# A change to a kernel

A Trainium2 kernel in raw Bass. Each change is traced through the code before it is run; then its result is given, and at the end why.

## The inputs

From the reference program:

~~~python
D_MODEL = 1024
BATCH = 1
SEQ = 256
DEPTH = 2
EXPAND = 2
MIX_W = EXPAND * D_MODEL
A_W = MIX_W // 2
B_W = MIX_W - A_W
POOL_WINDOWS = (2, 4, 8, 16)
POOL_GROUPS = len(POOL_WINDOWS)
POOL_CH = A_W // POOL_GROUPS
CONV_K = 31
IN0_W = A_W + 2 * B_W + MIX_W
HEAD_DIM = 64
N_HEADS = D_MODEL // HEAD_DIM
ATT_W = N_HEADS * HEAD_DIM
IN1_W = 4 * ATT_W
MOBA_BLOCK = 256
MOBA_TOPK = 3
Q_CHUNK = 32
N_EVEN = (DEPTH + 1) // 2
N_ODD = DEPTH // 2
EPS = 1e-6
kernel_name = "hybrid_pool_conformer_moba_block"
_drawn_inputs = setup_inputs
def setup_inputs(seed: int = 0) -> dict:
    key = jax.random.key(seed)
    ks = jax.random.split(key, 20)
    f32 = jnp.float32
    nrm = lambda k, shape, scale: jax.random.normal(k, shape, f32) * scale
    return {
        "x": nrm(ks[0], (BATCH, SEQ, D_MODEL), 1.0),
        "norm0_g": 1.0 + nrm(ks[1], (N_EVEN, D_MODEL), 0.05),
        "w_in0": nrm(ks[2], (N_EVEN, D_MODEL, IN0_W), D_MODEL ** -0.5),
        "pool_w": nrm(ks[3], (N_EVEN, POOL_GROUPS, POOL_CH, POOL_CH), POOL_CH ** -0.5),
        "pool_scale": 1.0 + nrm(ks[4], (N_EVEN, A_W), 0.1),
        "conv_w": nrm(ks[5], (N_EVEN, CONV_K, B_W), CONV_K ** -0.5),
        "conv_b": nrm(ks[6], (N_EVEN, B_W), 0.02),
        "cnorm_g": 1.0 + nrm(ks[7], (N_EVEN, B_W), 0.05),
        "cnorm_b": nrm(ks[8], (N_EVEN, B_W), 0.02),
        "w_out0": nrm(ks[9], (N_EVEN, MIX_W, D_MODEL), 0.5 * MIX_W ** -0.5),
        "norm1_g": 1.0 + nrm(ks[10], (N_ODD, D_MODEL), 0.05),
        "w_in1": nrm(ks[11], (N_ODD, D_MODEL, IN1_W), D_MODEL ** -0.5),
        "q_norm_g": 1.0 + nrm(ks[12], (N_ODD, HEAD_DIM), 0.05),
        "k_norm_g": 1.0 + nrm(ks[13], (N_ODD, HEAD_DIM), 0.05),
        "w_out1": nrm(ks[14], (N_ODD, ATT_W, D_MODEL), 0.5 * ATT_W ** -0.5),
    }
def setup_inputs(seed=0):
    import zlib
    import numpy as np
    out = dict(_drawn_inputs(seed))
    spreads = {}
    factors = {'norm0_g': 3.293,
     'pool_scale': 3.115,
     'conv_b': 8.0,
     'cnorm_g': 7.703,
     'cnorm_b': 8.0,
     'norm1_g': 6.1,
     'q_norm_g': 8.0,
     'k_norm_g': 8.0}
    for name, (base, spread) in spreads.items():
        noise = np.random.default_rng([zlib.crc32(name.encode()), seed]).standard_normal(out[name].shape)
        drawn = base * np.exp(spread * noise) if base else spread * noise
        out[name] = __import__('jax').numpy.asarray(drawn.astype(out[name].dtype))
    for name, factor in factors.items():
        out[name] = (out[name] * factor).astype(out[name].dtype)
    return out
~~~

## The kernel

This version passes the check below. Parts that the changes do not touch are left out, as marked.

~~~python
from contextlib import ExitStack
import concourse.bass as bass
from concourse import mybir
F32 = mybir.dt.float32
F32R = mybir.dt.float32r
ALU = mybir.AluOpType
ACT = mybir.ActivationFunctionType
AX_X = mybir.AxisListType.X
P = 128
S = 256
D = 1024
KD = D // P
TT = S // P
HEADS, DH = 16, 64
TAPS = 31
PAD = TAPS - 1
EPS = 1e-6
UNIT = 2048
UC = UNIT // KD
WINDOWS = (2, 4, 8, 16)
APAD = 16
FAR = 1.0e30
BG = [2 * i for i in range(4)]
BV = [2 * i + 1 for i in range(4)]
A = [8 + g for g in range(4)]
# ... lines 26 to 28 left out
OA = [21 + i for i in range(4)]
OB = [25 + i for i in range(4)]
Z1 = [29 + i for i in range(4)]
# ... lines 32 to 39 left out
G0, PS, CB, CG, CBETA, G1 = (8 * i for i in range(6))
GQ, GK = 48, 49
CW = 50
NV = CW + KD * TAPS
# ... lines 44 to 52 left out
S_AT = [6 * i + 2 for i in range(4)]
T_AT = [6 * i + 10 for i in range(4)]
# ... lines 55 to 60 stand in the diff
            return ctx.enter_context(nc.sbuf_tensor(name, shape, dt))
        def sem(name):
            return ctx.enter_context(nc.semaphore(name))
        raw = sb("raw", [P, RAW, UNIT])
        w_hi = sb("w_hi", [P, CUT, UNIT], F32R)
        w_lo = sb("w_lo", [P, CUT, UNIT], F32R)
        X = sb("X", [P, KD, S])
        H = sb("H", [P, KD, S])
        h_hi = sb("h_hi", [P, KD, S], F32R)
        h_lo = sb("h_lo", [P, KD, S], F32R)
        ya_hi = sb("ya_hi", [P, KD, S], F32R)
        ya_lo = sb("ya_lo", [P, KD, S], F32R)
        yb_hi = sb("yb_hi", [P, KD, S], F32R)
        yb_lo = sb("yb_lo", [P, KD, S], F32R)
        SQ = sb("SQ", [P, 2, 2 * S])
        root = sb("root", [P, S])
        rinv = sb("rinv", [P, S])
        V_ = sb("params", [P, NV])
# ... lines 79 to 84 stand in the diff
        scratch = sb("scratch", [P, 12800])
        at = 0
# ... lines 87 to 91 left out
        U = part(KD * (PAD + S)).rearrange("p (c t) -> p c t", c=KD)
        V = part(KD * S).rearrange("p (c t) -> p c t", c=KD)
        SZ = part(2 * KD * S).rearrange("p (c t) -> p c t", c=2 * KD)
        YP = part(KD * S).rearrange("p (c t) -> p c t", c=KD)
        SG = part(2 * S)
        AP = part(2 * (APAD + S)).rearrange("p (c t) -> p c t", c=2)
        W1 = part(2 * (APAD + S)).rearrange("p (c t) -> p c t", c=2)
# ... lines 99 to 104 stand in the diff
        kT = part(4 * S).rearrange("p (b c t) -> p b c t", b=2, c=2)
        vv = part(4 * S).rearrange("p (b t c) -> p b t c", b=2, t=2)
# ... lines 107 to 112 left out
        ss = part(2 * 8).rearrange("p (b c) -> p b c", b=2)
        sr = part(2 * 8).rearrange("p (b c) -> p b c", b=2)
        si = part(2 * 8).rearrange("p (b c) -> p b c", b=2)
        nmax = part(2 * 2).rearrange("p (b c) -> p b c", b=2)
        den = part(2 * 2).rearrange("p (b c) -> p b c", b=2)
        rden = part(2 * 2).rearrange("p (b c) -> p b c", b=2)
# ... lines 119 to 125 stand in the diff
        unit_done = sem("unit_done")
        sq_ready, sq_used = sem("sq_ready"), sem("sq_used")
# ... lines 128 to 133 stand in the diff
        sz_ready, yp_ready = sem("sz_ready"), sem("yp_ready")
        ya_ready, yahi_ready, yalo_ready = sem("ya_ready"), sem("yahi_ready"), sem("yalo_ready")
        tap = sem("tap")
        mean_sum, centred, normed, swished = sem("mean_sum"), sem("centred"), sem("normed"), sem("swished")
        yb_ready, ybhi_ready, yblo_ready = sem("yb_ready"), sem("ybhi_ready"), sem("yblo_ready")
        bank_closed, x_updated = sem("bank_closed"), sem("x_updated")
        sz1_ready = sem("sz1_ready")
        qk_sq, qk_ss, qk_sr, qk_si, qk_normed = (
            sem("qk_sq"), sem("qk_ss"), sem("qk_sr"), sem("qk_si"), sem("qk_normed"))
        qk_turned, qk_out, v_out = sem("qk_turned"), sem("qk_out"), sem("v_out")
        scored, neg_ready, exped, rden_ready, prob_ready = (
            sem("scored"), sem("neg_ready"), sem("exped"), sem("rden_ready"), sem("prob_ready"))
        p_turned, p_out, pv_done, oz_ready, ozhi_ready, ozlo_ready = (
            sem("p_turned"), sem("p_out"), sem("pv_done"), sem("oz_ready"), sem("ozhi_ready"), sem("ozlo_ready"))
        block = ctx.enter_context(nc.Block())
        def column(c, n=1):
            return V_[:, c:c + n]
        def halves(t, slot, half):
# ... lines 152 to 158 stand in the diff
                    if m in NATIVE:
                        sp.wait_ge(unit_done, m + 1)
# ... lines 161 to 168 stand in the diff
                sp.wait_ge(x_updated, 4 + m + 1)
                sp.dma_start(out[:, 2 * m:2 * m + 2, :], X[:, 2 * m:2 * m + 2, :]).then_inc(stored, 16)
            sp.wait_ge(stored, 64)
        @block.gpsimd
# ... lines 173 to 185 stand in the diff
                if n >= NU or n in NATIVE:
                    return
                s = cut_index(n)
                act.wait_ge(raw_in[n % RAW], 16 * (n // RAW + 1))
                if s >= CUT:
                    act.wait_ge(unit_done, CUTS[s - CUT] + 1)
                for half in range(2):
                    nc.scalar.copy(halves(w_hi, s % CUT, half), halves(raw, n % RAW, half)).then_inc(hi_cut, 1)
            def square(group, m, source):
                if m >= 2:
                    act.wait_ge(sq_used, 3 * group + m - 1)
                elif m == 1 and group >= 1:
                    act.wait_ge(rms_sum, group)
# ... lines 199 to 226 stand in the diff
                    act.wait_ge(ya_ready, i + 1)
                    nc.scalar.copy(ya_hi[:, 2 * i:2 * i + 2, :], SZ[:, 2 * i:2 * i + 2, :]).then_inc(yahi_ready, 1)
                if n in BG:
                    i = n // 2
                    act.wait_ge(unit_done, n + 1)
                    if i >= 1:
                        act.wait_ge(u_ready, i)
                    nc.scalar.activation(SG[:, :], bank[n % 4][:, :], ACT.Sigmoid).then_inc(sig_ready, 1)
                if n in A:
# ... lines 236 to 242 stand in the diff
                                   bank[n % 4][:, :].rearrange("p (c t) -> p c t", c=2)).then_inc(a_ready, 1)
                if n in ZB or n in ZA:
                    i = n - ZB[0] if n in ZB else n - ZA[0]
                    c = (KD if n in ZB else 0) + 2 * i
                    act.wait_ge(unit_done, n + 1)
                    nc.scalar.activation(SZ[:, c:c + 2, :], bank[n % 4][:, :].rearrange("p (c t) -> p c t", c=2),
                                         ACT.Silu).then_inc(sz_ready, 1)
                if n in ZB:
# ... lines 251 to 256 stand in the diff
                    for e in range(KD):
                        nc.scalar.mul(YP[:, e, :], bank[4 + e // 2][:, S * (e % 2):S * (e % 2) + S],
                                      column(PS + e)).then_inc(yp_ready, 1)
            cut_hi(OA[0] + 3)
# ... lines 261 to 282 stand in the diff
                    if h >= 2 and t == 0:
                        act.wait_ge(p_turned, h - 1)
                    nc.scalar.activation(prob[:, h % 2, a:b], neg[:, h % 2, a:b], ACT.Exp, scale=-1.0,
                                         bias=nmax[:, h % 2, t:t + 1],
                                         accum_out=den[:, h % 2, t:t + 1]).then_inc(exped, 1)
            def head_turn_out(h):
# ... lines 289 to 291 left out
                nc.scalar.copy(pT[:, h % 2, :], TR[:, 0:384]).then_inc(p_out, 1)
            def heads_hi(pair):
                act.wait_ge(oz_ready, pair + 1)
                nc.scalar.copy(ya_hi[:, pair, :], oz[:, pair % 2, :]).then_inc(ozhi_ready, 1)
            def attention_step(j, s):
# ... lines 297 to 302 left out
                        head_turn_out(4 * (j - 1) + i)
                if 0 <= j < 4 and s == V_AT[1] + 2:
# ... lines 305 to 324 stand in the diff
                if isq:
                    act.wait_ge(qs_set, 1)
                for c in range(2):
                    nc.scalar.mul((qT if isq else kT)[:, j % 2, c, :], TR[:, c * S:c * S + S],
                                  qscale[:, 2 * j + c:2 * j + c + 1] if isq else column(GK)).then_inc(qk_out, 1)
            for j in range(4):
                for u, n in enumerate((KU[j], QU[j], VU[j])):
                    for step in range(8):
                        s = 8 * u + step
                        attention_step(j - 1, s)
                        if step == 2:
                            cut_hi(n + 2)
                        if s == KT_AT:
                            qk_turn_out(j, 0)
# ... lines 339 to 345 stand in the diff
                            act.wait_ge(pv_done, 4 * (j - 1))
                        nc.scalar.copy(vv[:, j % 2, :, :], bank[n % 4][:, :].rearrange("p (t c) -> p t c", t=2)
                                       ).then_inc(v_out, 1)
            for s in range(STEPS + 10):
                attention_step(3 if s < STEPS else 4, s % STEPS)
                if s == 2:
                    cut_hi(O1[0] + 2)
                if s == 10:
                    cut_hi(O1[0] + 3)
        @block.vector
        def _(dve):
            def cut_lo(n):
                if n >= NU or n in NATIVE:
                    return
                s = cut_index(n)
                for half in range(2):
# ... lines 362 to 386 stand in the diff
                src = AP
                count = sum(lv + 2 for lv in range(g))
                for lv in range(g + 1):
                    shift = 1 << lv
                    lo = APAD if lv == g else 2 * shift
                    dst = (W1, W2)[lv % 2]
                    if lv:
                        dve.wait_ge(win, count + lv)
                    nc.vector.tensor_tensor(dst[:, :, lo:APAD + S], src[:, :, lo:APAD + S],
                                            src[:, :, lo - shift:APAD + S - shift], ALU.add).then_inc(win, 1)
# ... lines 397 to 399 left out
                inv = C_[:, IC + 15 * g:IC + 15 * g + F].unsqueeze(1).to_broadcast([P, 2, F])
                nc.vector.scalar_tensor_tensor(YP[:, 2 * g:2 * g + 2, F:S], src[:, :, APAD + F:APAD + S], 1.0 / width,
                                               AP[:, :, APAD + F:APAD + S], ALU.mult, ALU.subtract)
                if g == 0:
                    dve.wait_ge(const_in, 16)
                nc.vector.tensor_tensor(FX[:, :, 0:F], src[:, :, APAD:APAD + F], inv, ALU.mult).then_inc(win, 1)
                dve.wait_ge(win, count + g + 2)
                nc.vector.tensor_tensor(YP[:, 2 * g:2 * g + 2, 0:F], FX[:, :, 0:F], AP[:, :, APAD:APAD + F],
                                        ALU.subtract).then_inc(pooled, 1)
            done = 0
# ... lines 410 to 442 stand in the diff
                    g = m - ZB[0]
                    dve.wait_ge(phi_ready, g + 1)
                    nc.vector.tensor_tensor(yb_lo[:, 2 * g:2 * g + 2, :], YP[:, 2 * g:2 * g + 2, :],
                                            yb_hi[:, 2 * g:2 * g + 2, :].bitcast(F32), ALU.subtract).then_inc(plo_ready, 1)
                if m in ZA:
                    i = m - ZA[0]
                    dve.wait_ge(sz_ready, 4 + i + 1)
                    dve.wait_ge(yp_ready, 2 * i + 2)
                    nc.vector.tensor_tensor(SZ[:, 2 * i:2 * i + 2, :], SZ[:, 2 * i:2 * i + 2, :],
                                            YP[:, 2 * i:2 * i + 2, :], ALU.mult).then_inc(ya_ready, 1)
                taps(TAPS_PER_SLOT, (m + 1) // 2)
                if m in ZA:
                    dve.wait_ge(yahi_ready, i + 1)
# ... lines 456 to 475 stand in the diff
                    dve.wait_ge(swished, 2 * m + 2)
                    nc.vector.tensor_tensor(SZ[:, KD + 2 * m:KD + 2 * m + 2, :], SZ[:, KD + 2 * m:KD + 2 * m + 2, :],
                                            V[:, 2 * m:2 * m + 2, :], ALU.mult).then_inc(yb_ready, 1)
                if m >= 1:
# ... lines 480 to 486 stand in the diff
                    dve.wait_ge(bank_closed, 3 * layer + m + 1)
                else:
                    dve.wait_ge(unit_done, (Z1[0], NU)[layer])
# ... lines 490 to 498 stand in the diff
                if h >= 2:
                    dve.wait_ge(exped, 2 * h - 2)
                for t, (a, b) in enumerate(((0, 128), (128, 384))):
                    nc.vector.tensor_tensor_reduce(neg[:, h % 2, a:b], dist[:, a:b], SC[h % 2][:, a:b], slope, 3.0e38,
                                                   ALU.add, ALU.min,
                                                   nmax[:, h % 2, t:t + 1]).then_inc(neg_ready, 1)
            def head_scale(h):
                dve.wait_ge(exped, 2 * h + 2)
                nc.vector.reciprocal(rden[:, h % 2, :], den[:, h % 2, :]).then_inc(rden_ready, 1)
# ... lines 508 to 523 left out
            def attention_step(j, s):
# ... lines 525 to 533 left out
                if j >= 1 and s == V_AT[3] + 1 - STEPS:
# ... lines 535 to 551 stand in the diff
                nc.vector.tensor_tensor(qn[:, isq, :, :].rearrange("p t (h d) -> p (t h) d", d=DH), src,
                                        si[:, isq, :].unsqueeze(2).to_broadcast([P, 8, DH]),
                                        ALU.mult).then_inc(qk_normed, 1)
            for j in range(4):
                for u, n in enumerate((KU[j], QU[j], VU[j])):
                    for step in range(8):
                        attention_step(j - 1, 8 * u + step)
                        if step == 2:
                            cut_lo(n + 2)
# ... lines 561 to 571 left out
        def _(pe):
            def product(dst, stationary, moving, start, stop):
                (wh, wl), (ah, al) = stationary, moving
                nc.tensor.matmul(dst, wh, ah, start=start, stop=False, skip_group_check=True)
                nc.tensor.matmul(dst, wh, al, start=False, stop=False, skip_group_check=True)
                return nc.tensor.matmul(dst, wl, ah, start=False, stop=stop, skip_group_check=True)
# ... lines 578 to 582 left out
                    pe.wait_ge(lo_cut, 2 * cut_index(n) + half + 1)
# ... lines 584 to 594 stand in the diff
                    dst = bank[n % 4][:, c * S:c * S + S]
                    start, stop = k == 0 and c == 0, k == KD - 1
# ... lines 597 to 603 stand in the diff
                if k % 4 == 0:
                    arrived(n, k // 4)
                _, (wh, wl) = piece(n, k * UC, (k + 1) * UC)
                for t in range(TT):
                    ah, al = h_hi[:, k, t * P:t * P + P], h_lo[:, k, t * P:t * P + P]
                    last = product(bank[n % 4][:, t * UC:t * UC + UC], (ah, al), (wh, wl),
                                   k == 0 and t == 0, k == KD - 1)
                if k == KD - 1:
                    last.then_inc(unit_done, 1)
            def out_product(n, kt, m, y, tile, acc, start, stop):
                a = kt * D + m * P
                wr, wp = piece(n, a, a + P)
                y_hi, y_lo = y
# ... lines 617 to 640 stand in the diff
                    arrived(n, g // 2)
# ... lines 642 to 647 stand in the diff
                        wr, wp = piece(n, a, a + P)
                        last = product(bank[4 + g][:, e * S:e * S + S], wp,
                                       (yb_hi[:, 2 * g + ct, :], yb_lo[:, 2 * g + ct, :]), ct == 0 and e == 0, ct == 1)
            last.then_inc(unit_done, 1)
            for n in ZA:
# ... lines 653 to 659 stand in the diff
                for kt in range(2):
                    arrived(n, kt)
# ... lines 662 to 673 stand in the diff
                for kt in range(2):
                    arrived(n, kt)
# ... lines 676 to 682 stand in the diff
                for m in range(KD):
                    for u, n in enumerate(units):
                        for kt in range(2):
                            last = out_product(n, kt, m, y, first_tile + 2 * u + kt, acc, False, u == len(units) - 1 and kt == 1)
                        if m == KD - 1 and u == 0 and len(units) == 2:
# ... lines 688 to 701 stand in the diff
                for c in range(2):
                    for t in range(TT):
                        last = nc.tensor.transpose(TR[:, c * S + t * P:c * S + t * P + P],
                                                   qn[:, isq, t, c * P:c * P + P], ident)
                last.then_inc(qk_turned, 1)
# ... lines 707 to 720 left out
            def head_turn(h):
                pe.wait_ge(prob_ready, 2 * h + 2)
                turn_bank_free()
                for i, (a, b) in enumerate(((0, 0), (128, 128), (256, 256))):
                    last = nc.tensor.transpose(TR[:, a:a + P], prob[:, h % 2, b:b + P], ident)
# ... lines 726 to 773 left out
            for i in range(3):
                n = O1[i]
                for kt in range(2):
                    pe.wait_ge(ozlo_ready, 2 * i + kt + 1)
                    arrived(n, kt)
                    for m in range(KD):
# ... lines 780 to 782 left out
                        last = out_product(n, kt, m, (ya_hi, ya_lo), 2 * i + kt, 0, i == 0 and kt == 0, False)
# ... lines 784 to 788 left out
def kernel(x, norm0_g, w_in0, pool_w, pool_scale, conv_w, conv_b, cnorm_g, cnorm_b, w_out0,
# ... lines 790 to 793 left out
    def tiles(v):
# ... lines 795 to 799 left out
    units = []
# ... lines 801 to 811 left out
    taps = np.asarray(conv_w)[0].reshape(TAPS, KD, P).transpose(2, 1, 0).reshape(P, KD * TAPS)
    twice = [np.concatenate([np.asarray(g)[0]] * 2)[:, None] for g in (q_norm_g, k_norm_g)]
    vec = np.concatenate([tiles(norm0_g), tiles(pool_scale), tiles(conv_b), tiles(cnorm_g), tiles(cnorm_b),
# ... lines 815 to 834 left out
~~~

## The check

Each version is built for the chip and then run in the instruction-level simulator with its race detector on. The run must end, and the outputs must be finite and agree with the reference within bounds. A version can fail by a data race, a semaphore race, a deadlock, NaN or inf, wrong values, a read of memory that it has not written, or a refusal by the build. The simulator fills memory that was never written with NaN and refuses most reads of bytes that still belong to an earlier tile. The race detector takes semaphore waits and drains, with what follows from them, as order. Queue order serves between TensorE's matmuls and transposes, except in the row-tile case below; on another engine it does not order a compute instruction's write after an earlier compute instruction's read, whatever the distance. It also counts as data races, when nothing orders them, two engines on one PSUM bank and 32-partition quadrant, reads included; two matmuls from different row tiles of one tiling mode into one bank and quadrant; and two Pool instructions in which different Q7 cores both read or both write the same 16 partitions, the cores being counted from each operand's start partition. A wait on an engine's compute instruction covers its earlier compute instructions. Most reads of SBUF or PSUM bytes last written under another tensor's name are refused, padding included.

## Change 1, to the kernel above

~~~diff
--- before.py
+++ after.py
@@ -55,6 +55,11 @@
 V_AT = [6 * i + 13 for i in range(4)]
 KT_AT, QT_AT = 12, 20
 TAPS_PER_SLOT = 11
+CONV_GROUPS = ((0, 1), (2, 3), (4, 5, 6))
+CONV_PE = 7
+CONV_CUT = 16
+CONV_ORDER = [(c, k) for group in CONV_GROUPS for k in range(TAPS) for c in group]
+EARLY = (BG[0], BV[0]), (Z1[0], Z1[1])
 def hybrid_trunk(nc, xT, w, vec, const, out):
     with ExitStack() as ctx:
         def sb(name, shape, dt=F32):
@@ -79,6 +84,7 @@
         C_ = sb("consts", [P, NC])
         ones = sb("ones", [P, P])
         eps = sb("eps", [P, 1])
+        mhalf = sb("mhalf", [P, 8])
         qscale = sb("qscale", [P, KD])
         ident = C_[:, IDN:IDN + P]
         dist = C_[:, DIST:DIST + 384]
@@ -99,6 +105,7 @@
         W2 = part(2 * (APAD + S)).rearrange("p (c t) -> p c t", c=2)
         FX = part(2 * 15).rearrange("p (c t) -> p c t", c=2)
         assert at <= 12800
+        diag = SZ[:, 0:KD, :].rearrange("p c t -> p (c t)").rearrange("p (k m) -> p k m", m=P)
         at = 0
         SZ1 = part(KD * S).rearrange("p (c t) -> p c t", c=KD)
         qT = part(4 * S).rearrange("p (b c t) -> p b c t", b=2, c=2)
@@ -119,7 +126,8 @@
         assert at <= 12800
         bank = [ctx.enter_context(nc.psum_tensor(f"bank{i}", [P, 512], F32)) for i in range(8)]
         TR, SC, PV = bank[4], (bank[5], bank[6]), bank[7]
-        x_in, vec_in, const_in, stored = sem("x_in"), sem("vec_in"), sem("const_in"), sem("stored")
+        x_in = [sem(f"x_in{i}") for i in range(2)]
+        vec_in, const_in, stored = sem("vec_in"), sem("const_in"), sem("stored")
         raw_in = [sem(f"raw_in{i}") for i in range(RAW)]
         ones_set, pads_set, qs_set = sem("ones_set"), sem("pads_set"), sem("qs_set")
         hi_cut, lo_cut = sem("hi_cut"), sem("lo_cut")
@@ -128,6 +136,8 @@
         rms_sum = sem("rms_sum")
         root_ready, rinv_ready = sem("root_ready"), sem("rinv_ready")
         h_ready, hhi_ready, hlo_ready = sem("h_ready"), sem("hhi_ready"), sem("hlo_ready")
+        late = sem("late")
+        diag_ready, conv_done, conv_out = sem("diag_ready"), sem("conv_done"), sem("conv_out")
         sig_ready, u_ready = sem("sig_ready"), sem("u_ready")
         a_ready, win, pooled, phi_ready, plo_ready = (
             sem("a_ready"), sem("win"), sem("pooled"), sem("phi_ready"), sem("plo_ready"))
@@ -152,7 +162,8 @@
             return t[:, slot, half * (UNIT // 2):(half + 1) * (UNIT // 2)]
         @block.sync
         def _(sp):
-            sp.dma_start(X[:, :, :], xT).then_inc(x_in, 16)
+            for i in range(2):
+                sp.dma_start(X[:, 4 * i:4 * i + 4, :], xT[:, 4 * i:4 * i + 4, :]).then_inc(x_in[i], 16)
             for n in range(NU):
                 m = n - RAW
                 if m >= 0:
@@ -161,8 +172,6 @@
                     else:
                         sp.wait_ge(lo_cut, 2 * cut_index(m) + 2)
                 sp.dma_start(raw[:, n % RAW, :], w[n, :, :]).then_inc(raw_in[n % RAW], 16)
-                if n == 0:
-                    sp.dma_start(V_[:, :], vec).then_inc(vec_in, 16)
                 if n == 3:
                     sp.dma_start(C_[:, :], const).then_inc(const_in, 16)
             for m in range(4):
@@ -173,13 +182,27 @@
         def _(pool):
             nc.gpsimd.memset(ones[:, :], 1.0 / D).then_inc(ones_set, 1)
             nc.gpsimd.memset(eps[:, :], EPS).then_inc(ones_set, 1)
+            nc.gpsimd.memset(mhalf[:, :], -0.5).then_inc(pads_set, 1)
             nc.gpsimd.memset(U[:, :, 0:PAD], 0.0).then_inc(pads_set, 1)
             nc.gpsimd.memset(AP[:, :, 0:APAD], 0.0).then_inc(pads_set, 1)
             pool.wait_ge(vec_in, 16)
             pool.wait_ge(const_in, 16)
-            pool.wait_ge(pads_set, 2)
+            pool.wait_ge(pads_set, 3)
             nc.gpsimd.tensor_tensor(qscale[:, :], C_[:, QSC:QSC + KD], column(GQ).to_broadcast([P, KD]),
                                     ALU.mult).then_inc(qs_set, 1)
+            for a, b in ((0, CONV_CUT), (CONV_CUT, TAPS)):
+                pool.wait_ge(qs_set, 1)
+                if a:
+                    pool.wait_ge(conv_done, 1)
+                w0 = CW + TAPS * CONV_PE
+                nc.gpsimd.tensor_tensor(diag[:, 0:b - a, :], ident.unsqueeze(1).to_broadcast([P, b - a, P]),
+                                        V_[:, w0 + a:w0 + b].unsqueeze(2).to_broadcast([P, b - a, P]),
+                                        ALU.mult).then_inc(diag_ready, 1)
+            for r in range(8):
+                pool.wait_ge(qk_ss, r + 1)
+                nc.gpsimd.tensor_scalar(sr[:, r % 2, :], ss[:, r % 2, :], EPS, None, ALU.add).then_inc(qk_sr, 1)
+                pool.wait_ge(qk_sr, r + 1)
+                nc.gpsimd.tensor_tensor(si[:, r % 2, :], sr[:, r % 2, :], mhalf[:, :], ALU.pow).then_inc(qk_si, 1)
         @block.scalar
         def _(act):
             def cut_hi(n):
@@ -199,28 +222,30 @@
                 elif group >= 1:
                     act.wait_ge(sq_used, 3 * group)
                 nc.scalar.activation(SQ[:, m % 2, :], source[:, 2 * m:2 * m + 2, :], ACT.Square).then_inc(sq_ready, 1)
-            def rms_squares(group, layer):
-                for m in range(4):
-                    if layer == 0:
-                        if m == 0:
-                            act.wait_ge(x_in, 16)
-                    else:
-                        act.wait_ge(x_updated, m + 1)
-                    square(group, m, X)
             def take_root(source, n):
                 act.wait_ge(rms_sum, n)
                 nc.scalar.activation(root[:, :], source[:, 0:S], ACT.Sqrt, bias=eps[:, 0:1]).then_inc(root_ready, 1)
-            def cut_h(layer):
-                for k in range(KD):
-                    act.wait_ge(h_ready, KD * layer + k + 1)
-                    nc.scalar.copy(h_hi[:, k, :], H[:, k, :]).then_inc(hhi_ready, 1)
+            def high_h(step, m):
+                act.wait_ge(h_ready, 4 * step + m + 1)
+                to = h_hi if step % 2 else ya_hi
+                nc.scalar.copy(to[:, 2 * m:2 * m + 2, :], H[:, 2 * m:2 * m + 2, :]).then_inc(hhi_ready, 1)
+            def late_gate(layer, i, dst, func, done):
+                act.wait_ge(late, 2 * layer + i + 1)
+                nc.scalar.activation(dst, dst, func).then_inc(done, 1)
+            act.dma_start(V_[:, :], vec).then_inc(vec_in, 16)
+            for m in range(4):
+                high_h(0, m)
+            for m in range(4):
+                square(0, m, X)
+            cut_hi(0)
+            cut_hi(1)
             act.wait_ge(ones_set, 2)
-            rms_squares(0, 0)
             take_root(bank[4], 1)
-            cut_hi(0)
-            cut_h(0)
-            cut_hi(1)
-            for n in range(OA[0] + 1):
+            cut_hi(2)
+            for m in range(4):
+                high_h(1, m)
+            late_gate(0, 0, SG[:, :], ACT.Sigmoid, sig_ready)
+            for n in range(1, OA[0] + 1):
                 cut_hi(n + 2)
                 if n - 1 in ZA:
                     i = n - 1 - ZA[0]
@@ -236,7 +261,7 @@
                     g = n - A[0]
                     act.wait_ge(unit_done, n + 1)
                     if g == 0:
-                        act.wait_ge(pads_set, 2)
+                        act.wait_ge(pads_set, 3)
                     else:
                         act.wait_ge(pooled, g)
                     nc.scalar.copy(AP[:, :, APAD:APAD + S],
@@ -251,6 +276,10 @@
                     g = n - ZB[0]
                     act.wait_ge(pooled, g + 1)
                     nc.scalar.copy(yb_hi[:, 2 * g:2 * g + 2, :], YP[:, 2 * g:2 * g + 2, :]).then_inc(phi_ready, 1)
+                if n == A[3]:
+                    act.wait_ge(conv_done, 2)
+                    nc.scalar.activation(V[:, CONV_PE, :], bank[5][:, 0:S], ACT.Identity,
+                                         bias=column(CB + CONV_PE)).then_inc(conv_out, 1)
                 if n == PW:
                     act.wait_ge(unit_done, n + 1)
                     act.wait_ge(plo_ready, 4)
@@ -261,22 +290,27 @@
             for m in range(4):
                 act.wait_ge(centred, m + 1)
                 square(1, m, V)
+            cut_hi(OB[0])
             take_root(bank[1], 2)
-            for m in range(4):
-                for c in (2 * m, 2 * m + 1):
+            cut_hi(OB[1])
+            for m in range(5):
+                for c in (2 * m, 2 * m + 1) if m < 4 else ():
                     act.wait_ge(normed, m + 1)
                     nc.scalar.activation(V[:, c, :], V[:, c, :], ACT.Silu, bias=column(CBETA + c),
                                          scale=column(CG + c)).then_inc(swished, 1)
                 if m >= 1:
                     act.wait_ge(yb_ready, m)
                     nc.scalar.copy(yb_hi[:, 2 * m - 2:2 * m, :], SZ[:, KD + 2 * m - 2:KD + 2 * m, :]).then_inc(ybhi_ready, 1)
-            act.wait_ge(yb_ready, 4)
-            nc.scalar.copy(yb_hi[:, 6:8, :], SZ[:, KD + 6:KD + 8, :]).then_inc(ybhi_ready, 1)
-            for n in range(OA[0] + 4, Z1[0] + 2):
+            for n in range(OB[2], Z1[2]):
                 cut_hi(n)
-            rms_squares(2, 1)
+            for m in range(4):
+                act.wait_ge(x_updated, m + 1)
+                square(2, m, X)
+                high_h(2, m)
             take_root(bank[0], 3)
-            cut_h(1)
+            cut_hi(Z1[2])
+            for m in range(4):
+                high_h(3, m)
             def head_exp(h):
                 for t, (a, b) in enumerate(((0, 128), (128, 384))):
                     act.wait_ge(neg_ready, 2 * h + t + 1)
@@ -305,20 +339,22 @@
                     heads_hi(2 * j)
                 if j >= 1 and s == V_AT[3] + 2 - STEPS:
                     heads_hi(2 * j - 1)
-            for n in Z1:
-                cut_hi(n + 2)
-                act.wait_ge(unit_done, n + 1)
-                i = n - Z1[0]
-                nc.scalar.activation(SZ1[:, 2 * i:2 * i + 2, :], bank[n % 4][:, :].rearrange("p (c t) -> p c t", c=2),
-                                     ACT.Silu).then_inc(sz1_ready, 1)
-            def qk_norm(n, j, isq):
+            for i, n in enumerate(Z1):
+                if i:
+                    cut_hi(n + 2)
+                to = SZ1[:, 2 * i:2 * i + 2, :]
+                if n in EARLY[1]:
+                    late_gate(1, i, to, ACT.Silu, sz1_ready)
+                else:
+                    act.wait_ge(unit_done, n + 1)
+                    nc.scalar.activation(to, bank[n % 4][:, :].rearrange("p (c t) -> p c t", c=2),
+                                         ACT.Silu).then_inc(sz1_ready, 1)
+            def qk_squares(n, j, isq):
                 r = 2 * j + isq
                 act.wait_ge(unit_done, n + 1)
                 if r >= 1:
                     act.wait_ge(qk_ss, r)
                 nc.scalar.activation(sq1[:, :], bank[n % 4][:, :], ACT.Square, scale=DH ** -0.5).then_inc(qk_sq, 1)
-                act.wait_ge(qk_ss, r + 1)
-                nc.scalar.activation(sr[:, isq, :], ss[:, isq, :], ACT.Sqrt, bias=eps[:, 0:1]).then_inc(qk_sr, 1)
             def qk_turn_out(j, isq):
                 r = 2 * j + isq
                 act.wait_ge(qk_turned, r + 1)
@@ -339,7 +375,7 @@
                         if s == QT_AT:
                             qk_turn_out(j, 1)
                     if u < 2:
-                        qk_norm(n, j, u)
+                        qk_squares(n, j, u)
                     else:
                         act.wait_ge(unit_done, n + 1)
                         if j >= 2:
@@ -362,25 +398,47 @@
                     dve.wait_ge(hi_cut, 2 * s + half + 1)
                     nc.vector.tensor_tensor(halves(w_lo, s % CUT, half), halves(raw, n % RAW, half),
                                             halves(w_hi, s % CUT, half).bitcast(F32), ALU.subtract).then_inc(lo_cut, 1)
-            def normed_h(layer):
-                g = (G0, G1)[layer]
-                root_count = 1 if layer == 0 else 3
-                dve.wait_ge(root_ready, root_count)
+            def gained(layer, m):
+                for c in (2 * m, 2 * m + 1):
+                    last = nc.vector.tensor_scalar(H[:, c, :], X[:, c, :], column((G0, G1)[layer] + c), None, ALU.mult)
+                last.then_inc(h_ready, 1)
+            def low_h(step, m):
+                dve.wait_ge(hhi_ready, 4 * step + m + 1)
+                hi, lo = (h_hi, h_lo) if step % 2 else (ya_hi, ya_lo)
+                nc.vector.tensor_tensor(lo[:, 2 * m:2 * m + 2, :], H[:, 2 * m:2 * m + 2, :],
+                                        hi[:, 2 * m:2 * m + 2, :].bitcast(F32), ALU.subtract).then_inc(hlo_ready, 1)
+            def take_inverse(n):
+                dve.wait_ge(root_ready, n)
                 nc.vector.reciprocal(rinv[:, :], root[:, :]).then_inc(rinv_ready, 1)
-                dve.wait_ge(rinv_ready, root_count)
-                if layer == 0:
-                    dve.wait_ge(vec_in, 16)
-                for k in range(KD + 1):
-                    if k < KD:
-                        nc.vector.scalar_tensor_tensor(H[:, k, :], X[:, k, :], column(g + k), rinv[:, :],
-                                                       ALU.mult, ALU.mult).then_inc(h_ready, 1)
-                    if k >= 1:
-                        dve.wait_ge(hhi_ready, KD * layer + k)
-                        nc.vector.tensor_tensor(h_lo[:, k - 1, :], H[:, k - 1, :], h_hi[:, k - 1, :].bitcast(F32),
-                                                ALU.subtract).then_inc(hlo_ready, 1)
-            normed_h(0)
+                dve.wait_ge(rinv_ready, n)
+            def over_rms(layer):
+                for m in range(5):
+                    if m < 4:
+                        nc.vector.tensor_tensor(H[:, 2 * m:2 * m + 2, :], H[:, 2 * m:2 * m + 2, :],
+                                                rinv[:, :].unsqueeze(1).to_broadcast([P, 2, S]),
+                                                ALU.mult).then_inc(h_ready, 1)
+                    if m:
+                        low_h(2 * layer + 1, m - 1)
+            def scale_late(layer, i, dst):
+                n = EARLY[layer][i]
+                dve.wait_ge(unit_done, n + 1)
+                nc.vector.tensor_tensor(dst, bank[n % 4][:, :].rearrange("p (c t) -> p c t", c=2),
+                                        rinv[:, :].unsqueeze(1).to_broadcast([P, 2, S]), ALU.mult).then_inc(late, 1)
+            SG2 = SG[:, :].rearrange("p (c t) -> p c t", c=2)
+            dve.wait_ge(vec_in, 16)
+            for m in range(5):
+                if m < 4:
+                    if m % 2 == 0:
+                        dve.wait_ge(x_in[m // 2], 16)
+                    gained(0, m)
+                if m:
+                    low_h(0, m - 1)
             cut_lo(0)
             cut_lo(1)
+            take_inverse(1)
+            over_rms(0)
+            scale_late(0, 0, SG2)
+            cut_lo(2)
             def window_sums(g):
                 width = WINDOWS[g]
                 dve.wait_ge(a_ready, g + 1)
@@ -410,33 +468,37 @@
             def taps(count, ready):
                 nonlocal done
                 for _ in range(count):
-                    pair, rest = divmod(done, 2 * TAPS)
-                    if pair >= ready:
+                    if done == len(CONV_ORDER):
                         return
-                    k, b = divmod(rest, 2)
-                    c = 2 * pair + b
+                    c, k = CONV_ORDER[done]
+                    group = next(g for g in CONV_GROUPS if c in g)
+                    if max(group) // 2 >= ready:
+                        return
                     src = U[:, c, k:k + S]
                     wk = column(CW + TAPS * c + k)
                     if k == 0:
-                        if b == 0:
-                            dve.wait_ge(u_ready, pair + 1)
+                        if c == group[0]:
+                            dve.wait_ge(u_ready, max(group) // 2 + 1)
                         nc.vector.tensor_scalar(V[:, c, :], src, wk, column(CB + c), ALU.mult, ALU.add).then_inc(tap, 1)
                     else:
-                        dve.wait_ge(tap, done - 1)
+                        dve.wait_ge(tap, done - len(group) + 1)
                         nc.vector.scalar_tensor_tensor(V[:, c, :], src, wk, V[:, c, :],
                                                        ALU.mult, ALU.add).then_inc(tap, 1)
                     done += 1
-            dve.wait_ge(pads_set, 2)
-            for n in range(OA[0] + 1):
+            dve.wait_ge(pads_set, 3)
+            for n in range(1, OA[0] + 1):
                 cut_lo(n + 2)
                 m = n - 1
                 if m in BV:
                     i = m // 2
                     dve.wait_ge(sig_ready, i + 1)
                     dve.wait_ge(unit_done, m + 1)
-                    nc.vector.tensor_tensor(U[:, 2 * i:2 * i + 2, PAD:PAD + S],
-                                            bank[m % 4][:, :].rearrange("p (c t) -> p c t", c=2),
-                                            SG[:, :].rearrange("p (c t) -> p c t", c=2), ALU.mult).then_inc(u_ready, 1)
+                    value = bank[m % 4][:, :].rearrange("p (c t) -> p c t", c=2)
+                    if m in EARLY[0]:
+                        scale_late(0, 1, W1[:, :, 0:S])
+                        dve.wait_ge(late, 2)
+                        value = W1[:, :, 0:S]
+                    nc.vector.tensor_tensor(U[:, 2 * i:2 * i + 2, PAD:PAD + S], value, SG2, ALU.mult).then_inc(u_ready, 1)
                 if m in A:
                     window_sums(m - A[0])
                 if m in ZB:
@@ -456,20 +518,19 @@
                     nc.vector.tensor_tensor(ya_lo[:, 2 * i:2 * i + 2, :], SZ[:, 2 * i:2 * i + 2, :],
                                             ya_hi[:, 2 * i:2 * i + 2, :].bitcast(F32), ALU.subtract).then_inc(yalo_ready, 1)
             cut_lo(OA[0] + 3)
-            taps(2 * TAPS * 4, 4)
-            assert done == TAPS * KD
+            taps(len(CONV_ORDER), 4)
             dve.wait_ge(mean_sum, 1)
             for m in range(4):
                 nc.vector.tensor_tensor(V[:, 2 * m:2 * m + 2, :], V[:, 2 * m:2 * m + 2, :],
                                         bank[0][:, 0:S].unsqueeze(1).to_broadcast([P, 2, S]),
                                         ALU.subtract).then_inc(centred, 1)
-            dve.wait_ge(root_ready, 2)
-            nc.vector.reciprocal(rinv[:, :], root[:, :]).then_inc(rinv_ready, 1)
-            dve.wait_ge(rinv_ready, 2)
+            cut_lo(OB[0])
+            take_inverse(2)
             dve.wait_ge(sq_ready, 8)
             for m in range(4):
                 nc.vector.tensor_tensor(V[:, 2 * m:2 * m + 2, :], V[:, 2 * m:2 * m + 2, :],
                                         rinv[:, :].unsqueeze(1).to_broadcast([P, 2, S]), ALU.mult).then_inc(normed, 1)
+            cut_lo(OB[1])
             dve.wait_ge(sz_ready, 8)
             for m in range(5):
                 if m < 4:
@@ -480,7 +541,7 @@
                     dve.wait_ge(ybhi_ready, m)
                     nc.vector.tensor_tensor(yb_lo[:, 2 * m - 2:2 * m, :], SZ[:, KD + 2 * m - 2:KD + 2 * m, :],
                                             yb_hi[:, 2 * m - 2:2 * m, :].bitcast(F32), ALU.subtract).then_inc(yblo_ready, 1)
-            for n in range(OA[0] + 4, Z1[0] + 2):
+            for n in range(OB[2], Z1[2]):
                 cut_lo(n)
             def residual(m, layer):
                 if m < 3:
@@ -490,9 +551,16 @@
                 nc.vector.tensor_tensor(X[:, 2 * m:2 * m + 2, :], X[:, 2 * m:2 * m + 2, :],
                                         bank[(4, 0)[layer] + m][:, :].rearrange("p (c t) -> p c t", c=2),
                                         ALU.add).then_inc(x_updated, 1)
-            for m in range(4):
-                residual(m, 0)
-            normed_h(1)
+            for m in range(5):
+                if m < 4:
+                    residual(m, 0)
+                    dve.wait_ge(x_updated, m + 1)
+                    gained(1, m)
+                if m:
+                    low_h(2, m - 1)
+            take_inverse(3)
+            over_rms(1)
+            cut_lo(Z1[2])
             def head_bias(h):
                 slope = 2.0 ** (-8.0 * (h + 1) / HEADS)
                 dve.wait_ge(scored, h + 1)
@@ -535,17 +603,17 @@
                     heads_gate(2 * j - 1)
                 if j >= 1 and s == V_AT[3] + 3 - STEPS:
                     heads_lo(2 * j - 1)
-            for n in Z1:
-                cut_lo(n + 2)
-            dve.wait_ge(const_in, 16)
+            for i, n in enumerate(Z1):
+                if i:
+                    cut_lo(n + 2)
+                if n in EARLY[1]:
+                    scale_late(1, i, SZ1[:, 2 * i:2 * i + 2, :])
             def qk_norm(n, j, isq):
                 r = 2 * j + isq
                 src = bank[n % 4][:, :].rearrange("p (h d) -> p h d", d=DH)
                 dve.wait_ge(qk_sq, r + 1)
                 nc.vector.tensor_reduce(ss[:, isq, :], sq1[:, :].rearrange("p (h d) -> p h d", d=DH),
                                         AX_X, ALU.add).then_inc(qk_ss, 1)
-                dve.wait_ge(qk_sr, r + 1)
-                nc.vector.reciprocal(si[:, isq, :], sr[:, isq, :]).then_inc(qk_si, 1)
                 dve.wait_ge(qk_si, r + 1)
                 if r >= 2:
                     dve.wait_ge(qk_turned, r - 1)
@@ -584,11 +652,12 @@
             def piece(n, a, b):
                 s = cut_index(n) % CUT
                 return raw[:, n % RAW, a:b], (w_hi[:, s, a:b], w_lo[:, s, a:b])
-            def channel_step(n, k, h_wait):
+            def channel_step(n, k, h_wait=None):
                 if k % 4 == 0:
                     arrived(n, k // 4)
-                if h_wait is not None:
-                    pe.wait_ge(hlo_ready, KD * h_wait + k + 1)
+                if h_wait is not None and k % 2 == 0:
+                    pe.wait_ge(hlo_ready, 4 * h_wait + k // 2 + 1)
+                hi, lo = (ya_hi, ya_lo) if n in EARLY[0] + EARLY[1] else (h_hi, h_lo)
                 for c in range(2):
                     a = k * UC + c * P
                     wr, wp = piece(n, a, a + P)
@@ -597,7 +666,7 @@
                     if n in NATIVE:
                         last = nc.tensor.matmul(dst, wr, H[:, k, :], start=start, stop=stop, skip_group_check=True)
                     else:
-                        last = product(dst, wp, (h_hi[:, k, :], h_lo[:, k, :]), start, stop)
+                        last = product(dst, wp, (hi[:, k, :], lo[:, k, :]), start, stop)
                 if k == KD - 1:
                     last.then_inc(unit_done, 1)
             def token_step(n, k):
@@ -617,24 +686,37 @@
                 return product(bank[acc + m // 2][:, S * (m % 2):S * (m % 2) + S], wp,
                                (y_hi[:, tile, :], y_lo[:, tile, :]), start and m % 2 == 0, stop)
             pe.wait_ge(ones_set, 1)
-            def rms_sums(first, dst):
-                for m in range(4):
-                    pe.wait_ge(sq_ready, first + m + 1)
-                    nc.tensor.matmul(dst[:, 0:S], ones[:, :], SQ[:, m % 2, 0:S], start=(m == 0), stop=False)
-                    nc.tensor.matmul(dst[:, 0:S], ones[:, :], SQ[:, m % 2, S:2 * S], start=False,
-                                     stop=(m == 3)).then_inc(rms_sum if m == 3 else sq_used, 1)
-            rms_sums(0, bank[4])
+            def square_sums(group, m, dst):
+                pe.wait_ge(sq_ready, 4 * group + m + 1)
+                nc.tensor.matmul(dst[:, 0:S], ones[:, :], SQ[:, m % 2, 0:S], start=(m == 0), stop=False,
+                                 skip_group_check=True)
+                nc.tensor.matmul(dst[:, 0:S], ones[:, :], SQ[:, m % 2, S:2 * S], start=False, stop=(m == 3),
+                                 skip_group_check=True).then_inc(rms_sum if m == 3 else sq_used, 1)
+            def conv_taps(a, b):
+                if a == 0:
+                    pe.wait_ge(u_ready, CONV_PE // 2 + 1)
+                pe.wait_ge(diag_ready, 1 if a == 0 else 2)
+                for k in range(a, b):
+                    last = nc.tensor.matmul(bank[5][:, 0:S], diag[:, k - a, :], U[:, CONV_PE, k:k + S],
+                                            start=(k == 0), stop=(k == TAPS - 1), skip_group_check=True)
+                last.then_inc(conv_done, 1)
             for n in range(PW):
                 if n >= 4:
                     m = n - 4
-                    if m in BG:
+                    if m in BG and m not in EARLY[0]:
                         pe.wait_ge(sig_ready, m // 2 + 1)
+                    elif m in BG:
+                        pe.wait_ge(late, 1)
                     elif m in BV:
                         pe.wait_ge(u_ready, m // 2 + 1)
                     elif m in A:
                         pe.wait_ge(a_ready, m - A[0] + 1)
                 for k in range(KD):
-                    channel_step(n, k, 0 if n == 0 else None)
+                    channel_step(n, k, {0: 0, 2: 1}.get(n))
+                    if n == 0 and k >= 4:
+                        square_sums(0, k - 4, bank[4])
+                if n in (A[0], A[2]):
+                    conv_taps(*((0, CONV_CUT) if n == A[0] else (CONV_CUT, TAPS)))
             n = PW
             for g in range(4):
                 if g % 2 == 0:
@@ -642,6 +724,7 @@
                 pe.wait_ge(plo_ready, g + 1)
                 if g == 0:
                     pe.wait_ge(root_ready, 1)
+                    pe.wait_ge(conv_out, 1)
                 for ct in range(2):
                     for e in range(2):
                         a = (2 * g + ct) * UC + e * P
@@ -653,7 +736,18 @@
                 if n != ZA[3]:
                     pe.wait_ge(sz_ready, n - ZA[0] + 2)
                 for k in range(KD):
-                    channel_step(n, k, None)
+                    channel_step(n, k)
+            def channel_mean(tiles):
+                for c in tiles:
+                    if c == CONV_PE:
+                        pe.wait_ge(conv_out, 1)
+                    else:
+                        group = next(g for g in CONV_GROUPS if c in g)
+                        pe.wait_ge(tap, CONV_ORDER.index((group[-1], TAPS - 1)) + 1)
+                    last = nc.tensor.matmul(bank[0][:, 0:S], ones[:, :], V[:, c, :], start=(c == CONV_PE), stop=(c == 6),
+                                            skip_group_check=True)
+                if tiles[-1] == 6:
+                    last.then_inc(mean_sum, 1)
             pe.wait_ge(yp_ready, KD)
             for i, n in enumerate(OA):
                 pe.wait_ge(yalo_ready, i + 1)
@@ -662,12 +756,14 @@
                     for m in range(KD):
                         last = out_product(n, kt, m, (ya_hi, ya_lo), 2 * i + kt, 4, i == 0 and kt == 0, False)
                 last.then_inc(unit_done, 1)
-            pe.wait_ge(sz_ready, 8)
-            pe.wait_ge(tap, KD * TAPS)
-            for c in range(KD):
-                last = nc.tensor.matmul(bank[0][:, 0:S], ones[:, :], V[:, c, :], start=(c == 0), stop=(c == KD - 1))
-            last.then_inc(mean_sum, 1)
-            rms_sums(4, bank[1])
+                if i == 0:
+                    pe.wait_ge(sz_ready, 8)
+                    channel_mean((CONV_PE, 0, 1, 2, 3))
+                if i == 1:
+                    channel_mean((4, 5, 6))
+                if i == 2:
+                    for m in range(4):
+                        square_sums(1, m, bank[1])
             for i in range(2):
                 n = OB[i]
                 pe.wait_ge(yblo_ready, i + 1)
@@ -676,7 +772,7 @@
                     for m in range(KD):
                         last = out_product(n, kt, m, (yb_hi, yb_lo), 2 * i + kt, 4, False, False)
                 last.then_inc(unit_done, 1)
-            def closing(units, y, first_tile, acc, ready):
+            def closing(units, y, first_tile, acc, ready, sums=False):
                 pe.wait_ge(ready[0], ready[1])
                 for n in units:
                     arrived(n, 1)
@@ -688,14 +784,17 @@
                             last.then_inc(unit_done, 1)
                     if m % 2 == 1 and m < KD - 1:
                         last.then_inc(bank_closed, 1)
+                    if m in (4, 6) and sums:
+                        square_sums(2, m // 2 - 2, bank[0])
                 last.then_inc(unit_done, 1)
-            closing(OB[2:], (yb_hi, yb_lo), 4, 4, (yblo_ready, 4))
-            rms_sums(8, bank[0])
+            closing(OB[2:], (yb_hi, yb_lo), 4, 4, (yblo_ready, 4), sums=True)
             for n in Z1:
                 if n % 4 == 0:
                     pe.wait_ge(root_ready, 3)
                 for k in range(KD):
-                    channel_step(n, k, 1 if n == Z1[0] else None)
+                    channel_step(n, k, {Z1[0]: 2, Z1[2]: 3}.get(n))
+                    if n == Z1[0] and k in (1, 6):
+                        square_sums(2, 2 if k == 1 else 3, bank[0])
             def turn_qk(j, isq):
                 pe.wait_ge(qk_normed, 2 * j + isq + 1)
                 turn_bank_free()
~~~

### Trace

1. The hunks in order.
 - Constants: conv groups, `CONV_PE = 7`, and `EARLY` = units (0, 1) and (Z1[0], Z1[1]) = (29, 30).
 - New `mhalf` [P, 8]. `diag` is a view of `SZ[:, 0:8, :]`: 2048 floats, 16 matrices of 128.
 - `x_in` becomes two semaphores; new `late`, `diag_ready`, `conv_done`, `conv_out`.
 - Sync: x arrives in two halves, and the `vec` load moves to the scalar queue.
 - Pool: `mhalf`, two diag builds, and the q/k inverse root by `pow`.
 - Scalar: `high_h`, `late_gate`, a new opening order, the conv output, moved cuts.
 - Vector: `gained`, `low_h`, `over_rms`, `scale_late`, regrouped taps.
 - Tensor: `square_sums` woven into unit 0, into `closing` and into Z1[0]; `conv_taps` in bank 5; `channel_mean` among the OA units.

2. Opening, vector side. `dve.wait_ge(vec_in, 16)`, then `gained(0, m)` behind `x_in[m // 2]`. For m = 0 and 2 the wait names half 0 and half 1, so tiles 0–3 and 4–7 have landed. Each `gained` issues two `tensor_scalar` ops and increments on the second. `high_h(0, m)` waits for `h_ready` 1, 2, 3, 4 and writes `ya_hi`; `low_h(0, m)` waits for `hhi_ready` m+1. The scalar squares read X with no x wait of their own, but `high_h(0, 3)` has waited for `h_ready` 4, which follows both halves. Those reads are ordered.

3. Opening, scalar side. After the vec load the queue holds four `high_h(0, m)`, then `square(0, m, X)` for m = 0..3, then `cut_hi(0)` and `cut_hi(1)`. In `square`, `if m >= 2: act.wait_ge(sq_used, 3 * group + m - 1)`. At group 0:
 - m = 0: no wait, slot 0, `sq_ready` = 1.
 - m = 1: no wait, slot 1, `sq_ready` = 2.
 - m = 2: waits for `sq_used` >= 1.
 - m = 3: waits for `sq_used` >= 2.
 The `cut_hi(0)` behind them is the first producer of `hi_cut`.

4. Who raises `sq_used` to 1? Only `square_sums(0, 0, bank[4])`, through `.then_inc(rms_sum if m == 3 else sq_used, 1)`. Its place is `if n == 0 and k >= 4: square_sums(0, k - 4, bank[4])`, after `channel_step(0, 4, 0)`. The old `rms_sums(0, bank[4])` stood ahead of all units and needed no weights, so it could always free the SQ slots. It is removed.

5. Can the tensor queue reach k = 4 of unit 0? `channel_step(0, 0, 0)` begins with `if k % 4 == 0: arrived(n, k // 4)`, whose printed line is `pe.wait_ge(lo_cut, 2 * cut_index(n) + half + 1)`. For a unit that is cut, unit 0 waits for `lo_cut` >= 1, and at k = 4 for 2. `cut_lo(0)` has `dve.wait_ge(hi_cut, 2 * s + half + 1)`, hence `hi_cut` >= 1. That comes from `cut_hi(0)`, which sits behind squares 2 and 3 on the scalar queue.
 The ring is: ACT square 2 waits for `sq_used` 1; PE is at unit 0, k = 0 and waits for `lo_cut` 1; DVE is in `cut_lo(0)` and waits for `hi_cut` 1; ACT holds `cut_hi(0)` behind square 2. The scalar queue is strict FIFO by the Trainium skill's PSUM page, so `cut_hi(0)` cannot pass. No schedule escapes.

6. Does unit 0 get cut? `NATIVE` is in left-out lines. Were 0 in it, `cut_hi(0)` would return at once, PE would take `wr` straight from `raw`, and the ring would open. The printed lines lean the other way: `channel_step` selects `ya_hi, ya_lo` for unit 0, which only the split product reads, and `cut_hi(0)` and `cut_lo(0)` are placed by hand. This stays the one open condition.

7. The same weave at the second layer. `closing(OB[2:], ..., sums=True)` calls `square_sums(2, 0, bank[0])` after m = 4, waiting for `sq_ready` 9. Scalar `square(2, 0, X)` comes after `for n in range(OB[2], Z1[2]): cut_hi(n)`, that is 27..30. `cut_hi(30)` waits for `unit_done` of the unit CUT places earlier among the cut units. Unit 27's own increment comes only at `m == KD - 1 and u == 0`, after m = 4. With CUT = 3 and no native unit between, a second ring closes here. With CUT = 4 or more, it waits for unit 26 or earlier, already done. CUT is in left-out lines, so this is a second possible hang and not a certain one.

8. Early scaling. `scale_late(0, 0, SG2)` waits for `unit_done` 1, reads bank 0 and writes SG; `late_gate` waits for `late` 1 and applies the sigmoid in place. Unit 4 reuses bank 0 behind `pe.wait_ge(late, 1)`. Unit 1 goes through W1 with `dve.wait_ge(late, 2)`, and unit 5 waits for `u_ready` 1. The scaling is sound, as the rms factor is per token and commutes with the product.

9. Conv on PE. `diag` 0..15 is built, read by `conv_taps(0, 16)` after unit 8; the second build waits for `conv_done` 1. `u_ready` 4 covers tile 7, and Pool wrote the pads before `diag_ready`. Bank 5 is free until PW, which waits for `conv_out` 1. `SZ[:, 0:8]` is rewritten only at ZA, after ACT waited for `conv_done` 2 at A[3]. This closes.

10. Taps. With a group of two, `dve.wait_ge(tap, done - 1)` names the same channel's previous tap; with three, `done - 2` does. `channel_mean` starts bank 0 with tile 7 and stops at tile 6, after `sz_ready` 8 has released banks 0 and 1. These counts agree.

11. Pool inverse root. `sr[:, r % 2, :]` is overwritten for r + 2 only after `qk_ss` r + 3, which DVE issues after waiting for `qk_si` r + 1 and using `si`. `mhalf` was covered by `pads_set` 3. No operand lies in PSUM. This holds.

12. Weighing. The data accesses traced are ordered. The first thing met at run time is the opening ring of step 5, which is certain on every schedule when unit 0 is cut; step 7 adds a later ring that depends on CUT. The forecast is a hang at the start, the doubt being the unseen `NATIVE`.

Verdict before the run: it deadlocks (chance of passing: 25 in 100).

### Result

The version deadlocked.

~~~text
DeadlockException: Deadlock detected!
simulate(): machine quiescent with 35 timeline(s) still parked — deadlock:
  core 0 I-173: parked on SemWait { wait: SyncWait { sync_type: semaphore, id: 125, ant_name: Some("conv_done"), wait_mode: sem_ge_imm, wait_value: Some(1), wait_reg: None }, receive_overhead_ns: 35 }
  core 0 I-1762: parked on SemWait { wait: SyncWait { sync_type: semaphore, id: 113, ant_name: Some("lo_cut"), wait_mode: sem_ge_imm, wait_value: Some(1), wait_reg: None }, receive_overhead_ns: 12 }
  core 0 I-220: parked on SemWait { wait: SyncWait { sync_type: semaphore, id: 116, ant_name: Some("sq_used"), wait_mode: sem_ge_imm, wait_value: Some(1), wait_reg: None }, receive_overhead_ns: 8 }
[cut]
~~~

## Trying a fix

Step 5 found this ring. In the message, I-1762 parked on `lo_cut` 1 matches the tensor queue in unit 0, and I-220 parked on `sq_used` 1 matches scalar square 2. `conv_done` 1 is Pool's second diag build, a consequence. The rest is cut. `cut_hi(0)` must precede the squares.

~~~diff
--- before.py
+++ after.py
@@ -236,7 +236,7 @@
             for m in range(4):
                 high_h(0, m)
+            cut_hi(0)
             for m in range(4):
                 square(0, m, X)
-            cut_hi(0)
             cut_hi(1)
             act.wait_ge(ones_set, 2)
~~~

`cut_hi(0)` then needs only its raw slot, so `cut_lo(0)` raises `lo_cut` to 2, unit 0 passes k = 4 and `square_sums` frees both SQ slots. No count changes. The remaining risk is step 7: if CUT is 3, `cut_hi(30)` waits for unit 27 inside `closing`. The cut of O1[3] at step 10 of the last attention round already passed in the base, likely ahead of unit O1[0], which points to CUT of 4. Chance of passing: 77 in 100.

The patched version deadlocked.

~~~text
DeadlockException: Deadlock detected!
simulate(): machine quiescent with 66 timeline(s) still parked — deadlock:
  core 0 I-120: parked on SemWait { wait: SyncWait { sync_type: semaphore, id: 113, ant_name: Some("lo_cut"), wait_mode: sem_ge_imm, wait_value: Some(44), wait_reg: None }, receive_overhead_ns: 0 }
  core 0 I-1403: parked on SemWait { wait: SyncWait { sync_type: semaphore, id: 112, ant_name: Some("hi_cut"), wait_mode: sem_ge_imm, wait_value: Some(43), wait_reg: None }, receive_overhead_ns: 7 }
  core 0 I-1405: parked on DeviceAcquire { device: Engine { engine: DVE, component: WAIT_STAGE }, role: OTHER, parts: DeviceParts { mask: 65535, mode: 0 } }
  core 0 I-1407: parked on DeviceAcquire { device: Engine { engine: DVE, component: WAIT_STAGE }, role: OTHER, parts: DeviceParts { mask: 65535, mode: 0 } }
[cut]
~~~

### A second try, on top of the first

The opening ring is gone; one that it hid, step 7's, now shows. DVE parks on `hi_cut` 43 and sync on `lo_cut` 44, both for cut index 21, likely unit 30; the rest is cut. If CUT is 3, `cut_hi(30)` waits for `unit_done` 28, raised by unit 27 in `closing` after m = 7. After m = 4 PE stops in `square_sums(2, 0, bank[0])` for `sq_ready` 9, which `square(2, 0, X)` raises behind `cut_hi(30)`. DVE, in `cut_lo(30)`, has not begun `residual(0, 0)`, so `x_updated` stays 0 as well. The change set sums inside `closing` and left this cut ahead of the squares. A repair must move both halves of the cut behind the squares and residuals; moving one alone leaves a ring.

~~~diff
--- before.py
+++ after.py
@@ -302,5 +302,5 @@
                     act.wait_ge(yb_ready, m)
                     nc.scalar.copy(yb_hi[:, 2 * m - 2:2 * m, :], SZ[:, KD + 2 * m - 2:KD + 2 * m, :]).then_inc(ybhi_ready, 1)
-            for n in range(OB[2], Z1[2]):
+            for n in range(OB[2], Z1[1]):
                 cut_hi(n)
             for m in range(4):
@@ -308,4 +308,5 @@
                 square(2, m, X)
                 high_h(2, m)
+            cut_hi(Z1[1])
             take_root(bank[0], 3)
             cut_hi(Z1[2])
@@ -542,5 +543,5 @@
                     nc.vector.tensor_tensor(yb_lo[:, 2 * m - 2:2 * m, :], SZ[:, KD + 2 * m - 2:KD + 2 * m, :],
                                             yb_hi[:, 2 * m - 2:2 * m, :].bitcast(F32), ALU.subtract).then_inc(yblo_ready, 1)
-            for n in range(OB[2], Z1[2]):
+            for n in range(OB[2], Z1[1]):
                 cut_lo(n)
             def residual(m, layer):
@@ -559,4 +560,5 @@
                 if m:
                     low_h(2, m - 1)
+            cut_lo(Z1[1])
             take_inverse(3)
             over_rms(1)
~~~

With CUT of 3, `cut_hi(29)` needs unit 26, done before `closing`. Squares, residuals and `low_h(2, m)` then need only banks that `closing` and unit 29 release, and `cut_hi(30)` follows them, its own wait for unit 27 being met by then. The cuts keep their order, so every `hi_cut` and `lo_cut` count stands, and unit 30 runs after unit 29 on PE. The risk is that the stuck unit is not 30, or a later race not yet reached. Chance of passing: 83 in 100.

The patched version passed the check.

The pass confirms that the two moves together end both hangs; the patched version was not run on a chip. They cure by reordering queues, add no wait, and give up cutting unit 30 ahead of `square(2, m, X)` and `residual(m, 0)`. Try 1's "`cut_hi(0)` must precede the squares" is too strong: squares 0 and 1 wait for nothing, so it need only precede square 2. Its CUT of 4 and try 2's CUT of 3 and unit 30 were guesses at left-out lines; the first try's run speaks against 4. Try 2's "A repair must move both halves" is too strong as well. `closing` waits only for squares 0 and 1, so it is enough that the halves stand directly behind `square(2, 1, X)` and `residual(1, 0)`, and moving the sums out of `closing` would break that ring too. Its naming of unit 29 among what releases the banks is wrong: `residual(3, 0)` waits for `unit_done` 29, which the end of unit 28 raises.

## Why change 1 failed

An in-order queue must not hold a wait ahead of the work that leads to that wait's own increment; the Trainium skill's PSUM page calls ScalarE's and VectorE's queues strict FIFO.

Before the change `rms_sums(0, bank[4])` preceded every unit and needed no weights, so the SQ slots came free whatever the cuts did.

The second fault breaks the same rule with a reused cut slot. A cut that waits for a unit of `closing` may not stand ahead of a square that `closing` itself waits for, nor ahead of the residual that feeds the square. `rms_sums(8, bank[0])` used to follow all of `closing`, so its units ended without any square.

Both rings lie in the program's own order, so a chip would hang too.

The trace in hindsight. Step 5 decided the first hang and holds. Step 6 left `NATIVE` open; the run settled that unit 0 is cut, since a native unit 0 would have reached its `square_sums` and raised `sq_used`. Step 7 foresaw the second ring, on the condition that CUT is 3. The first try's run deadlocked at a cut of index 21, which fits unit 30 if nine native units precede it. That count and CUT stay likely, as neither is printed, but the patched version passed once that cut stood behind the squares and residuals. The forecast of the first try weighed step 7 too lightly by reading a larger CUT into lines that are not shown. Steps 8 to 11 were hardly reached in the run of change 1 itself; the patched version ran to the end with those lines as they stood, and the check found no race in them.

To carry over. When a reduction with a two-slot buffer is moved from ahead of or behind the weight-fed matmuls to among them, walk each in-order queue at every such place. Check that no fill which waits for a slot that only those matmuls free stands ahead of a weight cut that they need first, and that neither half of a cut which waits for a unit containing those matmuls stands ahead of a fill that they wait for, or of the work that feeds that fill.
